# A change to a kernel

A Trainium2 kernel in Tile. Each change is traced through the code before it is run; then its result is given, and at the end why.

## The inputs

From the reference program:

~~~python
D_MODEL = 2048
BATCH = 1
SEQ = 256
DEPTH = 1
NORM_EPS = 1e-5
DILATED_CONFIGS = ((128, 1), (512, 4), (2048, 16))
N_ATTN_GROUPS = 3
ATTN_HEADS_PER_GROUP = 8
ATTN_HEAD_DIM = 128
ATTN_WIDTH = N_ATTN_GROUPS * ATTN_HEADS_PER_GROUP * ATTN_HEAD_DIM
ATTN_OUT_WIDTH = ATTN_HEADS_PER_GROUP * ATTN_HEAD_DIM
ATTN_BLOCK = 128
ROPE_DIMS = ATTN_HEAD_DIM // 4
ROPE_THETA = 500000.0
SSD_INNER = 2 * D_MODEL
SSD_HEAD_DIM = 64
SSD_HEADS = SSD_INNER // SSD_HEAD_DIM
SSD_GROUPS = 8
SSD_HEADS_PER_GROUP = SSD_HEADS // SSD_GROUPS
SSD_STATE = 128
SSD_CONV = 4
SSD_CHUNK = 128
SSD_CONV_CH = SSD_INNER + 2 * SSD_GROUPS * SSD_STATE
N_BRANCHES = 2
SPLIT_SIZES = (ATTN_WIDTH, ATTN_WIDTH, ATTN_WIDTH, ATTN_OUT_WIDTH, SSD_INNER, SSD_CONV_CH, SSD_HEADS, N_BRANCHES * D_MODEL)
D_IN_PROJ = sum(SPLIT_SIZES)
kernel_name = "hybrid_dilated_attn_ssd_gated_block"
_drawn_inputs = setup_inputs
def setup_inputs(seed: int = 0) -> dict:
    key = jax.random.key(seed)
    ks = jax.random.split(key, 16)
    f32 = jnp.float32
    x = jax.random.normal(ks[0], (BATCH, SEQ, D_MODEL), f32)
    positions = (jnp.arange(SEQ, dtype=jnp.int32)[None, :]
                 + jax.random.randint(ks[1], (BATCH, 1), 0, 4096, dtype=jnp.int32))
    norm_w = 1.0 + 0.02 * jax.random.normal(ks[2], (DEPTH, D_MODEL), f32)
    w_in = jax.random.normal(ks[3], (DEPTH, D_MODEL, D_IN_PROJ), f32) * D_MODEL ** -0.5
    conv_w = jax.random.normal(ks[4], (DEPTH, SSD_CONV, SSD_CONV_CH), f32) * SSD_CONV ** -0.5
    conv_b = 0.02 * jax.random.normal(ks[5], (DEPTH, SSD_CONV_CH), f32)
    dt0 = jnp.exp(jax.random.uniform(ks[6], (DEPTH, SSD_HEADS), f32, math.log(1e-3), math.log(1e-1)))
    dt_bias = dt0 + jnp.log(-jnp.expm1(-dt0))
    a_log = jnp.log(jax.random.uniform(ks[7], (DEPTH, SSD_HEADS), f32, 1.0, 16.0))
    d_skip = 1.0 + 0.02 * jax.random.normal(ks[8], (DEPTH, SSD_HEADS), f32)
    ssd_norm_w = 1.0 + 0.02 * jax.random.normal(ks[9], (DEPTH, SSD_INNER), f32)
    w_attn_br = jax.random.normal(ks[10], (DEPTH, ATTN_OUT_WIDTH, D_MODEL), f32) * ATTN_OUT_WIDTH ** -0.5
    w_ssd_br = jax.random.normal(ks[11], (DEPTH, SSD_INNER, D_MODEL), f32) * SSD_INNER ** -0.5
    gate_b = 0.02 * jax.random.normal(ks[12], (DEPTH, N_BRANCHES, D_MODEL), f32)
    w_out = jax.random.normal(ks[13], (DEPTH, D_MODEL, D_MODEL), f32) * D_MODEL ** -0.5
    final_norm_w = 1.0 + 0.02 * jax.random.normal(ks[14], (D_MODEL,), f32)
    return {"x": x, "positions": positions, "norm_w": norm_w, "w_in": w_in, "conv_w": conv_w,
            "conv_b": conv_b, "dt_bias": dt_bias, "a_log": a_log, "d_skip": d_skip,
            "ssd_norm_w": ssd_norm_w, "w_attn_br": w_attn_br, "w_ssd_br": w_ssd_br,
            "gate_b": gate_b, "w_out": w_out, "final_norm_w": final_norm_w}
def setup_inputs(seed=0):
    import zlib
    import numpy as np
    out = dict(_drawn_inputs(seed))
    spreads = {}
    factors = {'norm_w': 3.643,
     'conv_b': 15.256,
     'd_skip': 64.0,
     'ssd_norm_w': 28.891,
     'gate_b': 8.0,
     'final_norm_w': 7.75}
    for name, (base, spread) in spreads.items():
        noise = np.random.default_rng([zlib.crc32(name.encode()), seed]).standard_normal(out[name].shape)
        drawn = base * np.exp(spread * noise) if base else spread * noise
        out[name] = jnp.asarray(drawn.astype(out[name].dtype))
    for name, factor in factors.items():
        out[name] = (out[name] * factor).astype(out[name].dtype)
    return out
~~~

## The kernel

This version passes the check below.

~~~python
import math
from contextlib import ExitStack
import numpy as np
import concourse.bacc as bacc
import concourse.bass as bass
import concourse.tile as tile
from concourse import mybir
from concourse.bass_utils import run_bass_kernel_spmd
from concourse.masks import make_identity
from concourse._compat import with_exitstack
F32 = mybir.dt.float32
FR = mybir.dt.float32r
BF = mybir.dt.bfloat16
I32 = mybir.dt.int32
AF = mybir.ActivationFunctionType
OP = mybir.AluOpType
PSUM = bass.MemoryType.PSUM
P = 128
S = 256
DM = 2048
KT = DM // P
HEADS = 8
NG = 3
HD = 128
GROUPS = 8
GH = 8
SSD_HEADS = GROUPS * GH
ROT = 32
CONV = 4
EPS = 1e-5
SCALE = HD ** -0.5
NEG = -1e30
C1 = 6.28125
C2 = 1.93500518798828125e-3
C3 = 3.0133989639580249786376953125e-07
C4 = 2.0 * math.pi - C1 - C2 - C3
ROUND = 12582912.0
PI_LOW = 3.1415925
HALF = 2048.0
@with_exitstack
def block_kernel(ctx: ExitStack, tc: tile.TileContext, a: dict, out: bass.AP):
    nc = tc.nc
    act, dve, pe, sp, pool = nc.scalar, nc.vector, nc.tensor, nc.sync, nc.gpsimd
    consts = ctx.enter_context(tc.tile_pool(name="consts", bufs=1))
    big = ctx.enter_context(tc.tile_pool(name="big", bufs=1))
    wts = ctx.enter_context(tc.tile_pool(name="wts", bufs=2))
    work = ctx.enter_context(tc.tile_pool(name="work", bufs=1))
    psum = ctx.enter_context(tc.tile_pool(name="psum", bufs=1, space=PSUM))
    cs_dram = nc.dram_tensor("cs_rows", (SSD_HEADS, S), F32, kind="Internal").ap()
    def ps(name, cols, bufs):
        return psum.tile([P, cols], F32, name=name, bufs=bufs)
    def ps_main():
        return ps("mm", 512, 4)
    def ps_tp():
        return ps("tp", 512, 2)
    def ps_o():
        return ps("po", 512, 1)
    def ps_sc():
        return ps("sc", 512, 1)
    def w_tile(name, cols, bufs):
        return work.tile([P, cols], F32, name=name, bufs=bufs)
    def g1():
        return w_tile("g1", 256, 5)
    def s1():
        return w_tile("s1", 256, 3)
    def small(name, eng=pool):
        t = consts.tile(list(a[name].shape), F32, name=name + "_sb")
        eng.dma_start(t, a[name])
        return t
    def every_row(dst, name, eng=pool):
        src = a[name]
        eng.dma_start(dst, bass.AP(tensor=src.tensor, offset=src.offset, ap=[[0, dst.shape[0]], [1, src.shape[1]]]))
    pending = []
    def step(n=2):
        for _ in range(n):
            if pending:
                try:
                    next(pending[0])
                except StopIteration:
                    pending.pop(0)
    def flush():
        while pending:
            step()
    def weights(src):
        cols = src.free_size()
        with tc.high_priority(offset=100000):
            raw = wts.tile([P, 1024], F32, name="raw", bufs=4)
            hi = wts.tile([P, 1024], FR, name="hi", bufs=4)
            lo = wts.tile([P, 1024], FR, name="lo", bufs=4)
            sp.dma_start(raw[:, :cols], src)
            act.copy(hi[:, :cols], raw[:, :cols])
            dve.tensor_sub(lo[:, :cols], raw[:, :cols], hi[:, :cols].bitcast(F32))
        return hi, lo
    def project(src, rhs, n=KT):
        step()
        pt = ps_main()
        for k in range(n):
            if k % 8 == 0:
                hi, lo = weights(src[:, k:k + 8].rearrange("p k c -> p (k c)"))
            w = slice(k % 8 * P, (k % 8 + 1) * P)
            pe.matmul(pt, hi[:, w], rhs[:, k].rearrange("p a t -> p (a t)"), start=k == 0, stop=False)
            pe.matmul(pt[:, :S], lo[:, w], rhs[:, k, 0], start=False, stop=k == n - 1)
        return pt
    def evac(dst, pt, scale=1.0, bias=None):
        tmp = g1()
        if bias is not None:
            act.activation(tmp, pt[:, S:], AF.Identity, bias=bias)
            dve.tensor_add(dst, pt[:, :S], tmp)
        elif scale != 1.0:
            act.mul(tmp, pt[:, S:], scale)
            dve.scalar_tensor_tensor(dst, pt[:, :S], scale, tmp, op0=OP.mult, op1=OP.add)
        else:
            act.copy(tmp, pt[:, S:])
            dve.tensor_add(dst, pt[:, :S], tmp)
    def silu_half(dst, half):
        th = g1()
        act.activation(th, half, AF.Tanh)
        dve.scalar_tensor_tensor(dst, th, 1.0, half, op0=OP.add, op1=OP.mult)
    def split(dst, src):
        act.copy(dst[:, 0], src)
        dve.tensor_sub(dst[:, 1], src, dst[:, 0].bitcast(F32))
    with tc.high_priority(offset=100000):
        nw = small("norm_w", sp)
    ones = consts.tile([P, P], F32, name="ones")
    dve.memset(ones, 1.0)
    ident = consts.tile([P, P], F32, name="ident")
    make_identity(nc, ident)
    xs = big.tile([P, KT, 2, S], FR, name="xs")
    xw = big.tile([P, KT, S], F32, name="xw", tag="ysum")
    xsq = big.tile([P, KT, S], F32, name="xsq", tag="oT")
    xu = big.tile([P, KT, 2, S], FR, name="xu", tag="ym")
    def load_x(i):
        k = slice(2 * i, 2 * i + 2)
        with tc.high_priority(offset=100000):
            sp.dma_start(xw[:, k], a["xT"][:, k])
        act.activation(xsq[:, k], xw[:, k], AF.Square)
        if i:
            pool.tensor_add(xsq[:, 0:2], xsq[:, 0:2], xsq[:, k])
        with tc.high_priority(offset=100000):
            for kk in range(2 * i, 2 * i + 2):
                dve.tensor_scalar(xw[:, kk], xw[:, kk], nw[:, kk:kk + 1], None, op0=OP.mult)
            act.copy(xu[:, k, 0], xw[:, k])
            dve.tensor_sub(xu[:, k, 1], xw[:, k], xu[:, k, 0].bitcast(F32))
    def rsqrt_mean(dst, total, n, tmp, tmp2):
        dve.tensor_scalar(tmp, total, 1.0 / n, EPS, op0=OP.mult, op1=OP.add)
        act.activation(tmp2, tmp, AF.Sqrt)
        dve.reciprocal(dst, tmp2)
        dve.tensor_mul(tmp2, dst, dst)
        dve.tensor_mul(tmp2, tmp2, tmp)
        dve.tensor_scalar(tmp2, tmp2, -0.5, 1.5, op0=OP.mult, op1=OP.add)
        dve.tensor_mul(dst, dst, tmp2)
    H = SSD_HEADS
    NV = NG * HD
    def apart(v):
        return v.rearrange("p (a h) -> p h a", h=2)
    def value_product(src, rhs, n, before=None):
        pv = [ps_main(), ps_main()]
        for kc in range(8):
            if before is not None:
                before(kc)
            hi, lo = weights(src[kc])
            for k in range(2):
                kk = kc * 2 + k
                w = slice(k * n, (k + 1) * n)
                x_hi, x_lo = apart(rhs[:, kk, 0]), apart(rhs[:, kk, 1])
                for t in range(2):
                    pe.matmul(pv[t][:, :n], x_hi[:, t], hi[:, w], start=kk == 0, stop=False)
                    pe.matmul(pv[t][:, :n], x_hi[:, t], lo[:, w], start=False, stop=False)
                    pe.matmul(pv[t][:, :n], x_lo[:, t], hi[:, w], start=False, stop=kk == KT - 1)
        return pv
    def values(pv, scale=1.0):
        v = w_tile("v", 2 * NV, 1).rearrange("p (t c) -> p t c", t=2)
        for t in range(2):
            act.mul(v[:, t], pv[t][:, :NV], scale if isinstance(scale, float) else scale[t])
        return v
    tok = consts.tile([P, 5, H], F32, name="tok")
    dt_b = consts.tile([P, H], F32, name="dt_b")
    every_row(dt_b, "dt_bias")
    a_neg = small("a_log")
    pv0 = value_product(a["w_v0"], xu, NV + H, before=load_x)
    pool.tensor_add(xsq[:, 0], xsq[:, 0], xsq[:, 1])
    tot = ps_o()
    for t in range(2):
        pe.matmul(tot[:, t:t + 1], apart(xsq[:, 0])[:, t], ones[:, :1], start=True, stop=True)
    rcol = work.tile([P, 6], F32, name="rcol")
    rsqrt_mean(rcol[:, 0:2], tot[:, 0:2], DM, rcol[:, 2:4], rcol[:, 4:6])
    rstd_ps = ps_tp()
    for t in range(2):
        pe.matmul(rstd_ps[:, t * P:(t + 1) * P], rcol[:, t:t + 1].to_broadcast([P, P]), ident, start=True, stop=True)
    rstd = w_tile("prev", 512, 1)[:, :S]
    act.copy(apart(rstd), rstd_ps[:, :S].rearrange("p (h a) -> p h a", h=2))
    def normalize():
        for i in range(4):
            k = slice(4 * i, 4 * i + 4)
            dve.tensor_mul(xw[:, k], xw[:, k], rstd[:, None, :].to_broadcast([P, 4, S]))
            act.copy(xs[:, k, 0], xw[:, k])
            dve.tensor_sub(xs[:, k, 1], xw[:, k], xs[:, k, 0].bitcast(F32))
            yield
    v0 = values(pv0, [rcol[:, 0:1], rcol[:, 1:2]])
    xv = w_tile("cb", S, 1)[:, :2 * H]
    for t in range(2):
        dve.scalar_tensor_tensor(xv[:, t * H:(t + 1) * H], pv0[t][:, NV:NV + H], rcol[:, t:t + 1], dt_b,
                                 op0=OP.mult, op1=OP.add)
    oT = big.tile([P, HEADS, 2, S], FR, name="oT", tag="oT")
    def step_sizes():
        scratch = w_tile("eight", GH * S, 1)
        e, r, s2, pol = (scratch[:, i * P:(i + 1) * P] for i in range(4))
        dve.scalar_tensor_tensor(e, xv, -1.0, xv, op0=OP.mult, op1=OP.max)
        act.activation(e, e, AF.Exp, scale=-1.0)
        dve.tensor_scalar(r, e, 2.0, None, op0=OP.add)
        dve.reciprocal(r, r)
        dve.tensor_mul(r, r, e)
        dve.tensor_mul(s2, r, r)
        dve.tensor_scalar(pol, s2, 2.0 / 15.0, None, op0=OP.mult)
        yield
        for n in (13, 11, 9, 7, 5, 3):
            dve.scalar_tensor_tensor(pol, pol, 2.0 / n, s2, op0=OP.add, op1=OP.mult)
        dve.scalar_tensor_tensor(pol, pol, 2.0, r, op0=OP.add, op1=OP.mult)
        dve.scalar_tensor_tensor(e, xv, 0.0, pol, op0=OP.max, op1=OP.add)
        act.activation(a_neg, a_neg, AF.Exp)
        dve.tensor_scalar(a_neg, a_neg, -1.0, None, op0=OP.mult)
        yield
        dp = ps_tp()
        for t in range(2):
            pe.transpose(dp[:H, t * P:(t + 1) * P], e[:, t * H:(t + 1) * H], ident)
        dt, cs, da, ex = (scratch[:H, 768 + i * S:768 + (i + 1) * S] for i in range(4))
        act.copy(apart(dt), dp[:H, :S].rearrange("p (h a) -> p h a", h=2))
        yield
        dve.tensor_scalar(da, dt, a_neg, None, op0=OP.mult)
        for c in range(2):
            ch = slice(c * P, (c + 1) * P)
            dve.tensor_tensor_scan(cs[:, ch], ones[:H], da[:, ch], 0.0, op0=OP.mult, op1=OP.add)
        pool.dma_start(cs_dram, cs)
        act.activation(ex[:, :P], cs[:, :P], AF.Exp, scale=-1.0, bias=cs[:, P - 1:P])
        dve.tensor_mul(ex[:, :P], ex[:, :P], dt[:, :P])
        yield
        t = ps_tp()
        for i, src in enumerate((dt[:, :P], dt[:, P:], cs[:, :P], cs[:, P:], ex[:, :P])):
            pe.transpose(t[:, i * H:(i + 1) * H], src, ident[:H, :H])
        act.copy(tok, t[:, :5 * H].rearrange("p (i h) -> p i h", h=H))
        yield
    freq = small("inv_freq")
    sign = small("sign")
    mask = consts.tile([P, 2 * 512], BF, name="mask")
    mask_f = w_tile("six", 6 * S, 2)[:, :2 * 512]
    pool.dma_start(mask_f, a["mask"])
    act.copy(mask, mask_f)
    tri = small("tri")
    conv_w = small("conv_w")
    conv_b = small("conv_b")
    d_col = small("d_col")
    ssd_nw = small("ssd_norm_w")
    gate_b = small("gate_b")
    act.mul(conv_w, conv_w, 0.5)
    act.mul(conv_b, conv_b, 0.5)
    cosb = consts.tile([ROT, S], F32, name="cosb")
    sinb = consts.tile([ROT, S], F32, name="sinb")
    def angles():
        pi = work.tile([ROT, S], I32, name="pos_i", tag="za")
        every_row(pi, "pos")
        ang, n, nh = (s1()[:ROT] for _ in range(3))
        dve.tensor_copy(ang, pi)
        dve.tensor_scalar(ang, ang, freq, None, op0=OP.mult)
        dve.tensor_scalar(n, ang, 1.0 / (2.0 * math.pi), ROUND, op0=OP.mult, op1=OP.add)
        dve.tensor_scalar(n, n, ROUND, None, op0=OP.subtract)
        dve.tensor_scalar(nh, n, 1.0 / HALF, ROUND, op0=OP.mult, op1=OP.add)
        dve.tensor_scalar(nh, nh, ROUND, HALF, op0=OP.subtract, op1=OP.mult)
        dve.tensor_sub(n, n, nh)
        yield
        for c in (C1, C2, C3, C4):
            dve.scalar_tensor_tensor(ang, nh, -c, ang, op0=OP.mult, op1=OP.add)
            dve.scalar_tensor_tensor(ang, n, -c, ang, op0=OP.mult, op1=OP.add)
        dve.tensor_scalar(ang, ang, PI_LOW, -PI_LOW, op0=OP.min, op1=OP.max)
        act.activation(sinb, ang, AF.Sin)
        act.activation(cosb, ang, AF.Sin, scale=0.5)
        dve.tensor_scalar(sinb, sinb, sign, None, op0=OP.mult)
        dve.tensor_mul(cosb, cosb, cosb)
        dve.tensor_scalar(cosb, cosb, -2.0, 1.0, op0=OP.mult, op1=OP.add)
        yield
    sq_sum = consts.tile([P, S], F32, name="sq_sum")
    def ssd_stream(g):
        xbc = w_tile("six", 6 * S, 2).rearrange("p (i t) -> p i t", t=S)
        for i in range(6):
            ct = g * 4 + i if i < 4 else 32 + (i - 4) * GROUPS + g
            pt = project(a["w_xbc"][ct], xs)
            xc = work.tile([P, S + CONV - 1], F32, name="xc", bufs=2)
            dve.memset(xc[:, :CONV - 1], 0.0)
            evac(xc[:, CONV - 1:], pt)
            acc = g1()
            act.activation(acc, xc[:, CONV - 1:], AF.Identity, bias=conv_b[:, ct:ct + 1],
                           scale=conv_w[:, ct, CONV - 1:CONV])
            for j in range(CONV - 1):
                dve.scalar_tensor_tensor(acc, xc[:, j:j + S], conv_w[:, ct, j:j + 1], acc,
                                         op0=OP.mult, op1=OP.add)
            silu_half(xbc[:, i], acc)
        flush()
        zs = w_tile("four", 4 * S, 1).rearrange("p (i t) -> p i t", t=S)
        for i in range(4):
            pt = project(a["w_z"][8 + g * 4 + i], xs)
            zh = g1()
            evac(zh, pt, scale=0.5)
            silu_half(zs[:, i], zh)
        return xbc, zs
    def ssd_side(g, xbc, zs):
        hs = slice(g * GH, (g + 1) * GH)
        b, c = xbc[:, 4], xbc[:, 5]
        csb = w_tile("eight", GH * S, 1).rearrange("p (j t) -> p j t", t=S)
        pool.dma_start(csb, bass.AP(tensor=cs_dram.tensor, offset=cs_dram.offset + g * GH * S,
                                    ap=[[0, P], [S, GH], [1, S]]))
        cb_ps = ps_o()
        for ch in range(2):
            t = slice(ch * P, (ch + 1) * P)
            pe.matmul(cb_ps[:, t], b[:, t], c[:, t], start=True, stop=True)
        cb = w_tile("cb", S, 1).rearrange("p (c l) -> p c l", c=2)
        dve.tensor_mul(cb, cb_ps[:, :S].rearrange("p (c l) -> p c l", c=2),
                       tri[:, None, :].to_broadcast([P, 2, P]))
        yield
        xdt = w_tile("xdt", 2 * 512, 1).rearrange("p (c f) -> p c f", c=2)
        xw = w_tile("xw", 512, 1)
        heads = lambda v: v.rearrange("p (j e) -> p j e", e=64)
        for ch in range(2):
            t = ps_tp()
            for i in range(4):
                pe.transpose(t[:, i * P:(i + 1) * P], xbc[:, i, ch * P:(ch + 1) * P], ident)
            dve.tensor_mul(heads(xdt[:, ch]), heads(t), tok[:, ch, hs, None].to_broadcast([P, GH, 64]))
            if ch == 0:
                dve.tensor_mul(heads(xw), heads(t), tok[:, 4, hs, None].to_broadcast([P, GH, 64]))
            yield
        t = ps_tp()
        pe.transpose(t[:, :P], b[:, :P], ident)
        bm = s1()[:, :P]
        act.copy(bm, t[:, :P])
        yield
        st = ps_tp()
        pe.matmul(st, bm, xw, start=True, stop=True)
        prev = w_tile("prev", 512, 1)
        act.copy(prev, st)
        cme = w_tile("cme", GH * P, 1).rearrange("p (j l) -> p j l", l=P)
        act.activation(cme, csb[:, :, P:], AF.Exp)
        dve.tensor_mul(cme, cme, c[:, None, P:].to_broadcast([P, GH, P]))
        yield
        for ch in range(2):
            t = slice(ch * P, (ch + 1) * P)
            for j in range(GH):
                dve.tensor_scalar(csb[:, j, t], csb[:, j, t], tok[:, 2 + ch, g * GH + j:g * GH + j + 1], 0.0,
                                  op0=OP.subtract, op1=OP.min)
            act.activation(csb[:, :, t], csb[:, :, t], AF.Exp)
            dve.tensor_mul(csb[:, :, t], csb[:, :, t], cb[:, ch, None, :].to_broadcast([P, GH, P]))
            yield
        for i in range(4):
            y = ps_o() if i % 2 else ps_sc()
            for h in range(2):
                j = 2 * i + h
                e = slice(j * 64, (j + 1) * 64)
                rows = slice(h * 64, (h + 1) * 64)
                pe.matmul(y[rows, :P], xdt[:, 0, e], csb[:, j, :P], start=True, stop=True)
                pe.matmul(y[rows, P:S], xdt[:, 1, e], csb[:, j, P:], start=True, stop=False)
                pe.matmul(y[rows, P:S], prev[:, e], cme[:, j], start=False, stop=True)
            ct = g * 4 + i
            yz = s1()
            dve.scalar_tensor_tensor(yz, xbc[:, i], d_col[:, ct:ct + 1], y[:, :S], op0=OP.mult, op1=OP.add)
            dve.tensor_mul(yz, yz, zs[:, i])
            if ct == 0:
                act.activation(sq_sum, yz, AF.Square)
            else:
                q = s1()
                act.activation(q, yz, AF.Square)
                dve.tensor_add(sq_sum, sq_sum, q)
            dst = ym[:, ct % KT]
            act.mul(dst[:, 0], yz, ssd_nw[:, ct:ct + 1])
            dve.scalar_tensor_tensor(dst[:, 1], yz, ssd_nw[:, ct:ct + 1], dst[:, 0].bitcast(F32),
                                     op0=OP.mult, op1=OP.subtract)
            yield
    swap = [(i + ROT // 2) % ROT for i in range(ROT)]
    def head_stream(h):
        src = xs if h else xu
        qk = w_tile("six", 6 * S, 2).rearrange("p (i t) -> p i t", t=S)
        for g in range(NG):
            for i, base in ((g, 0), (NG + g, NG * HEADS)):
                pt = project(a["w_qk"][base + g * HEADS + h], src)
                dst = qk[:, i].rearrange("p (h a) -> p h a", h=2)
                tmp = g1()
                act.copy(tmp, pt[:, S:])
                if h:
                    dve.tensor_add(dst, apart(pt[:, :S]), apart(tmp))
                else:
                    dve.tensor_add(tmp, pt[:, :S], tmp)
                    dve.tensor_mul(dst, apart(tmp), apart(rstd))
        flush()
        zh = g1()
        evac(zh, project(a["w_z"][h], src), scale=0.5)
        if h == 0:
            dve.tensor_mul(zh, zh, rstd)
        za = w_tile("za", S, 1)
        silu_half(za, zh)
        v = v0 if h == 0 else values(value_product(a["w_v"][h - 1], xs, NV))
        return qk, za, v
    def head_side(h, qk, za, v):
        both = w_tile("eight", GH * S, 1)
        sw = both[:ROT, :6 * S].rearrange("p (i t) -> p i t", t=S)
        rot = qk[:ROT]
        dve.stream_shuffle(sw, rot, swap)
        dve.tensor_mul(sw, sw, sinb[:, None, :].to_broadcast([ROT, 6, S]))
        dve.tensor_mul(rot, rot, cosb[:, None, :].to_broadcast([ROT, 6, S]))
        dve.tensor_add(rot, rot, sw)
        yield
        probs = w_tile("cme", 2 * 512, 1)
        pT = w_tile("xdt", 2 * 512, 1)
        o = ps_o()
        for t in range(2):
            tk = slice(t * P, (t + 1) * P)
            sc = ps_sc()
            pe.matmul(sc[:, :S], qk[:, 0, tk], qk[:, NG], start=True, stop=True)
            for g in (1, 2):
                pe.matmul(sc[:, (g + 1) * P:(g + 2) * P], qk[:, g, tk], qk[:, NG + g, tk], start=True, stop=True)
            p = probs[:, t * 512:(t + 1) * 512]
            st = work.tile([P, 4], F32, name="st", bufs=2)
            dve.tensor_tensor_reduce(p, sc, mask[:, t * 512:(t + 1) * 512], -SCALE, 3e38, op0=OP.add, op1=OP.min,
                                     accum_out=st[:, 0:1])
            act.activation(p, p, AF.Exp, bias=st[:, 0:1], scale=-1.0, accum_out=st[:, 1:2])
            dve.reciprocal(st[:, 2:3], st[:, 1:2])
            dve.tensor_scalar(p, p, st[:, 2:3], None, op0=OP.mult)
            yield
            tp = ps_tp()
            for i in range(4):
                pe.transpose(tp[:, i * P:(i + 1) * P], p[:, i * P:(i + 1) * P], ident)
            pt = pT[:, t * 512:(t + 1) * 512]
            act.copy(pt, tp)
            yield
        for t in range(2):
            for i, (kt, g) in enumerate(((0, 0), (1, 0), (t, 1), (t, 2))):
                pe.matmul(o[:, t * P:(t + 1) * P], v[:, kt, g * HD:(g + 1) * HD],
                          pT[:, t * 512 + i * P:t * 512 + (i + 1) * P], start=i == 0, stop=i == 3)
        oz = s1()
        dve.tensor_mul(apart(oz), o[:, :S].rearrange("p (h a) -> p h a", h=2), apart(za))
        split(oT[:, h], oz)
        yield
    def ssd_project(half):
        for m in range(KT):
            pt = project(a["w_ssd"][half, m], ym)
            tmp = g1()
            act.copy(tmp, pt[:, S:])
            if half:
                dve.tensor_add(ysum[:, m], ysum[:, m], tmp)
                dve.tensor_add(ysum[:, m], ysum[:, m], pt[:, :S])
            else:
                dve.tensor_add(ysum[:, m], pt[:, :S], tmp)
    def run_ssd(g):
        pending.append(ssd_side(g, *ssd_stream(g)))
    def run_head(h):
        pending.append(head_side(h, *head_stream(h)))
    pending += [normalize(), step_sizes(), angles()]
    run_head(0)
    ysum = big.tile([P, KT, S], F32, name="ysum", tag="ysum")
    ym = big.tile([P, KT, 2, S], FR, name="ym", tag="ym")
    for g in range(4):
        run_ssd(g)
    for h in range(1, 4):
        run_head(h)
    ssd_project(0)
    flush()
    for g in range(4, 8):
        run_ssd(g)
    for h in range(4, 8):
        run_head(h)
    flush()
    rs = consts.tile([P, S], F32, name="rs")
    tot2 = ps_o()
    pe.matmul(tot2[:, :S], ones, sq_sum, start=True, stop=True)
    rsqrt_mean(rs, tot2[:, :S], 2 * DM, g1(), g1())
    ssd_project(1)
    for m in range(KT):
        th = []
        for br in range(2):
            i = br * KT + m
            lg = g1()
            evac(lg, project(a["w_gate"][i], xs), bias=gate_b[:, i:i + 1])
            act.activation(lg, lg, AF.Tanh, scale=0.5)
            th.append(lg)
        ya = g1()
        evac(ya, project(a["w_attn"][m], oT, HEADS))
        dve.scalar_tensor_tensor(ya, th[0], 1.0, ya, op0=OP.add, op1=OP.mult)
        ys = ysum[:, m]
        dve.tensor_mul(ys, ys, rs)
        dve.scalar_tensor_tensor(ys, th[1], 1.0, ys, op0=OP.add, op1=OP.mult)
        dve.tensor_add(ya, ya, ys)
        act.mul(ym[:, m, 0], ya, 0.5)
        dve.scalar_tensor_tensor(ym[:, m, 1], ya, 0.5, ym[:, m, 0].bitcast(F32), op0=OP.mult, op1=OP.subtract)
    fw = w_tile("eight", DM, 1)
    every_row(fw, "final_norm_w")
    hres = big.tile([P, 2, DM], F32, name="hres", tag="ysum")
    ss = consts.tile([P, 2, 10], F32, name="ss")
    NB = 5
    edges = [0, 512, 1024, 1536, 1792, 2048]
    def out_block(nb, t, pt, xres):
        cols = slice(edges[nb], edges[nb + 1])
        n = cols.stop - cols.start
        dve.tensor_add(hres[:, t, cols], pt[:, :n], xres[:, t, :n])
        sqt = w_tile("prev", 512, 1)
        act.activation(sqt[:, :n], hres[:, t, cols], AF.Square, accum_out=ss[:, t, nb:nb + 1])
        dve.tensor_mul(hres[:, t, cols], hres[:, t, cols], fw[:, cols])
    def out_norm(t):
        rsqrt_mean(ss[:, t, 6:7], ss[:, t, 5:6], DM, ss[:, t, 7:8], ss[:, t, 8:9])
        for i in range(4):
            cols = slice(i * 512, (i + 1) * 512)
            if i % 2:
                act.mul(hres[:, t, cols], hres[:, t, cols], ss[:, t, 6:7])
            else:
                dve.tensor_scalar(hres[:, t, cols], hres[:, t, cols], ss[:, t, 6:7], None, op0=OP.mult)
            sp.dma_start(out[t * P:(t + 1) * P, cols], hres[:, t, cols])
    def residual(nb):
        n = edges[nb + 1] - edges[nb]
        xres = w_tile("cme", 4 * S, 1).rearrange("p (t c) -> p t c", t=2)
        pool.dma_start(xres[:, :, :n], a["x"].rearrange("(t p) d -> p t d", p=P)[:, :, edges[nb]:edges[nb + 1]])
        return xres
    for nb in range(NB - 1):
        n = edges[nb + 1] - edges[nb]
        xres = residual(nb)
        po = [ps_main(), ps_main()]
        per = 1024 // n
        for kk in range(KT):
            if kk % per == 0:
                hi, lo = weights(a[f"w_out{nb}"][kk // per])
            w = slice(kk % per * n, (kk % per + 1) * n)
            for t in range(2):
                tk = slice(t * P, (t + 1) * P)
                pe.matmul(po[t][:, :n], ym[:, kk, 0, tk], hi[:, w], start=kk == 0, stop=False)
                pe.matmul(po[t][:, :n], ym[:, kk, 0, tk], lo[:, w], start=False, stop=False)
                pe.matmul(po[t][:, :n], ym[:, kk, 1, tk], hi[:, w], start=False, stop=kk == KT - 1)
        for t in range(2):
            out_block(nb, t, po[t], xres)
    nb = NB - 1
    n = edges[nb + 1] - edges[nb]
    xres = residual(nb)
    wl = big.tile([P, 2, KT, n], FR, name="wl", tag="xs")
    for i in range(4):
        raw = wts.tile([P, 1024], F32, name="raw", bufs=4)
        sp.dma_start(raw, a[f"w_out{nb}"][i])
        k = slice(4 * i, 4 * i + 4)
        r3 = raw.rearrange("p (k c) -> p k c", k=4)
        act.copy(wl[:, 0, k], r3)
        dve.tensor_sub(wl[:, 1, k], r3, wl[:, 0, k].bitcast(F32))
    for t in range(2):
        tk = slice(t * P, (t + 1) * P)
        pt = ps_main()
        for kk in range(KT):
            pe.matmul(pt[:, :n], ym[:, kk, 0, tk], wl[:, 0, kk], start=kk == 0, stop=False)
            pe.matmul(pt[:, :n], ym[:, kk, 0, tk], wl[:, 1, kk], start=False, stop=False)
            pe.matmul(pt[:, :n], ym[:, kk, 1, tk], wl[:, 0, kk], start=False, stop=kk == KT - 1)
        out_block(nb, t, pt, xres)
        dve.tensor_reduce(ss[:, t, 5:6], ss[:, t, :NB], axis=mybir.AxisListType.X, op=OP.add)
        out_norm(t)
def layouts(x, positions, norm_w, w_in, conv_w, conv_b, dt_bias, a_log, d_skip, ssd_norm_w,
            w_attn_br, w_ssd_br, gate_b, w_out, final_norm_w):
    c = np.ascontiguousarray
    x, w = np.asarray(x)[0], np.asarray(w_in)[0]
    def blocks(cols):
        return c(cols.reshape(KT, P, -1, P).transpose(2, 1, 0, 3))
    sizes = (3072, 3072, 3072, 1024, 4096, 6144, SSD_HEADS, 2 * DM)
    q0, k0, v0, za0, zs0, xbc0, dt0, g0 = np.cumsum((0,) + sizes[:-1]).tolist()
    wv = w[:, v0:za0].reshape(8, 2, P, NG, HEADS, HD).transpose(4, 0, 2, 1, 3, 5).reshape(HEADS, 8, P, 2, NG * HD)
    wdt = w[:, dt0:g0].reshape(8, 2, P, SSD_HEADS).transpose(0, 2, 1, 3)
    def per_channel(v):
        return c(np.asarray(v).reshape(-1, P).T)
    key = np.arange(P)
    order = np.arange(S).reshape(-1, 2).T.reshape(-1)
    def mask(half):
        t = order[half * P:(half + 1) * P]
        d = t[:, None] - order[None, :]
        e = t[:, None] - t[None, :]
        rows = [np.where((d >= 0) & (d <= 128), 0.0, NEG)]
        rows += [np.where((e >= 0) & (e % dil == 0), 0.0, NEG) for dil in (4, 16)]
        return np.concatenate(rows, 1).astype(np.float32)
    half = ROT // 2
    freq = (500000.0 ** (-np.arange(half) / half)).astype(np.float32)
    wo = np.asarray(w_out)[0]
    edges = [0, 512, 1024, 1536, 1792, 2048]
    blocks_out = {}
    for i in range(5):
        n = edges[i + 1] - edges[i]
        blocks_out[f"w_out{i}"] = c(wo[:, edges[i]:edges[i + 1]].reshape(-1, 1024 // n, P, n).transpose(0, 2, 1, 3)
                                    .reshape(-1, P, 1024))
    return {
        **blocks_out,
        "xT": c(x.T.reshape(KT, P, S).transpose(1, 0, 2)),
        "x": c(x),
        "pos": c(np.asarray(positions).reshape(1, S)[:, order]),
        "norm_w": per_channel(np.asarray(norm_w)[0]),
        "w_qk": blocks(w[:, q0:v0]),
        "w_v0": c(np.concatenate([wv[0], wdt], -1).reshape(8, P, -1)),
        "w_v": c(wv[1:].reshape(HEADS - 1, 8, P, -1)),
        "w_z": blocks(w[:, za0:xbc0]),
        "w_xbc": blocks(w[:, xbc0:dt0]),
        "w_gate": blocks(w[:, g0:]),
        "conv_w": c(np.asarray(conv_w)[0].reshape(CONV, -1, P).transpose(2, 1, 0)),
        "conv_b": per_channel(np.asarray(conv_b)[0]),
        "dt_bias": np.asarray(dt_bias).reshape(1, -1),
        "a_log": np.asarray(a_log).reshape(-1, 1),
        "d_col": per_channel(np.repeat(np.asarray(d_skip)[0], 64)),
        "ssd_norm_w": per_channel(np.asarray(ssd_norm_w)[0]),
        "w_attn": c(np.asarray(w_attn_br)[0].reshape(HEADS, P, KT, P).transpose(2, 1, 0, 3)),
        "w_ssd": c(np.asarray(w_ssd_br)[0].reshape(2, KT, P, KT, P).transpose(0, 3, 2, 1, 4)),
        "gate_b": per_channel(np.asarray(gate_b)[0]),
        "final_norm_w": np.asarray(final_norm_w).reshape(1, DM),
        "tri": (key[None, :] >= key[:, None]).astype(np.float32),
        "mask": np.concatenate([mask(0), mask(1)], 1),
        "inv_freq": np.concatenate([freq, freq])[:, None].astype(np.float32),
        "sign": np.repeat(np.array([-1.0, 1.0], np.float32), half)[:, None],
    }
def build(arrays):
    nc = bacc.Bacc("TRN2", target_bir_lowering=False, num_devices=1)
    a = {n: nc.dram_tensor(n, v.shape, mybir.dt.from_np(v.dtype), kind="ExternalInput").ap()
         for n, v in arrays.items()}
    out = nc.dram_tensor("out", (S, DM), F32, kind="ExternalOutput").ap()
    with tile.TileContext(nc) as tc:
        block_kernel(tc, a, out)
    return nc
def kernel(**inputs):
    arrays = layouts(**inputs)
    nc = build(arrays)
    r = run_bass_kernel_spmd(nc, [arrays], core_ids=[0])
    return np.asarray(r.results[0]["out"]).reshape(1, S, DM)
~~~

## The check

Each version is built for the chip and then run in the instruction-level simulator with its race detector on. The run must end, and the outputs must be finite and agree with the reference within bounds. A version can fail by a data race, a semaphore race, a deadlock, NaN or inf, wrong values, a read of memory that it has not written, or a refusal by the build. The simulator fills memory that was never written with NaN and refuses most reads of bytes that still belong to an earlier tile. Tile gives a tile its slot at its first write; tiles of one tag take their slots in the order in which the code first writes them, while other ready work may be reordered; a deadlock over slots is found when the kernel is built. The race detector takes semaphore waits and drains, with what follows from them, as order. Queue order serves between TensorE's matmuls and transposes, except in the row-tile case below; on another engine it does not order a compute instruction's write after an earlier compute instruction's read, whatever the distance. It also counts as data races, when nothing orders them, two engines on one PSUM bank and 32-partition quadrant, reads included; two matmuls from different row tiles of one tiling mode into one bank and quadrant; and two Pool instructions in which different Q7 cores both read or both write the same 16 partitions, the cores being counted from each operand's start partition. A wait on an engine's compute instruction covers its earlier compute instructions. Most reads of SBUF or PSUM bytes last written under another tensor's name are refused, padding included.

## Change 1, to the kernel above

~~~diff
--- before.py
+++ after.py
@@ -197,7 +197,7 @@
             dve.tensor_sub(xs[:, k, 1], xw[:, k], xs[:, k, 0].bitcast(F32))
             yield
     v0 = values(pv0, [rcol[:, 0:1], rcol[:, 1:2]])
-    xv = w_tile("cb", S, 1)[:, :2 * H]
+    xv = w_tile("cb", S + P, 1)[:, :2 * H]
     for t in range(2):
         dve.scalar_tensor_tensor(xv[:, t * H:(t + 1) * H], pv0[t][:, NV:NV + H], rcol[:, t:t + 1], dt_b,
                                  op0=OP.mult, op1=OP.add)
@@ -231,11 +231,12 @@
             ch = slice(c * P, (c + 1) * P)
             dve.tensor_tensor_scan(cs[:, ch], ones[:H], da[:, ch], 0.0, op0=OP.mult, op1=OP.add)
         pool.dma_start(cs_dram, cs)
-        act.activation(ex[:, :P], cs[:, :P], AF.Exp, scale=-1.0, bias=cs[:, P - 1:P])
-        dve.tensor_mul(ex[:, :P], ex[:, :P], dt[:, :P])
+        dve.tensor_scalar(ex[:, :P], cs[:, :P], -1.0, cs[:, P - 1:P], op0=OP.mult, op1=OP.add)
+        neg = da
+        dve.tensor_scalar(neg, cs, -1.0, None, op0=OP.mult)
         yield
         t = ps_tp()
-        for i, src in enumerate((dt[:, :P], dt[:, P:], cs[:, :P], cs[:, P:], ex[:, :P])):
+        for i, src in enumerate((dt[:, :P], dt[:, P:], neg[:, :P], neg[:, P:], ex[:, :P])):
             pe.transpose(t[:, i * H:(i + 1) * H], src, ident[:H, :H])
         act.copy(tok, t[:, :5 * H].rearrange("p (i h) -> p i h", h=H))
         yield
@@ -308,44 +309,28 @@
         pool.dma_start(csb, bass.AP(tensor=cs_dram.tensor, offset=cs_dram.offset + g * GH * S,
                                     ap=[[0, P], [S, GH], [1, S]]))
         cb_ps = ps_o()
-        for ch in range(2):
-            t = slice(ch * P, (ch + 1) * P)
-            pe.matmul(cb_ps[:, t], b[:, t], c[:, t], start=True, stop=True)
-        cb = w_tile("cb", S, 1).rearrange("p (c l) -> p c l", c=2)
-        dve.tensor_mul(cb, cb_ps[:, :S].rearrange("p (c l) -> p c l", c=2),
-                       tri[:, None, :].to_broadcast([P, 2, P]))
+        pe.matmul(cb_ps[:, :S], b[:, :P], c, start=True, stop=True)
+        pe.matmul(cb_ps[:, S:S + P], b[:, P:], c[:, P:], start=True, stop=True)
+        cb = w_tile("cb", S + P, 1)
+        dve.tensor_mul(cb[:, :P], cb_ps[:, :P], tri)
+        dve.tensor_mul(cb[:, S:], cb_ps[:, S:S + P], tri)
+        act.copy(cb[:, P:S], cb_ps[:, P:S])
         yield
         xdt = w_tile("xdt", 2 * 512, 1).rearrange("p (c f) -> p c f", c=2)
-        xw = w_tile("xw", 512, 1)
         heads = lambda v: v.rearrange("p (j e) -> p j e", e=64)
         for ch in range(2):
             t = ps_tp()
             for i in range(4):
                 pe.transpose(t[:, i * P:(i + 1) * P], xbc[:, i, ch * P:(ch + 1) * P], ident)
             dve.tensor_mul(heads(xdt[:, ch]), heads(t), tok[:, ch, hs, None].to_broadcast([P, GH, 64]))
-            if ch == 0:
-                dve.tensor_mul(heads(xw), heads(t), tok[:, 4, hs, None].to_broadcast([P, GH, 64]))
             yield
-        t = ps_tp()
-        pe.transpose(t[:, :P], b[:, :P], ident)
-        bm = s1()[:, :P]
-        act.copy(bm, t[:, :P])
-        yield
-        st = ps_tp()
-        pe.matmul(st, bm, xw, start=True, stop=True)
-        prev = w_tile("prev", 512, 1)
-        act.copy(prev, st)
-        cme = w_tile("cme", GH * P, 1).rearrange("p (j l) -> p j l", l=P)
-        act.activation(cme, csb[:, :, P:], AF.Exp)
-        dve.tensor_mul(cme, cme, c[:, None, P:].to_broadcast([P, GH, P]))
-        yield
-        for ch in range(2):
-            t = slice(ch * P, (ch + 1) * P)
+        m1 = w_tile("cme", GH * P, 1).rearrange("p (j l) -> p j l", l=P)
+        for dst, src, col, lo in ((m1, csb[:, :, P:], 3, S), (csb[:, :, :P], csb[:, :, :P], 2, 0),
+                                  (csb[:, :, P:], csb[:, :, P:], 4, P)):
             for j in range(GH):
-                dve.tensor_scalar(csb[:, j, t], csb[:, j, t], tok[:, 2 + ch, g * GH + j:g * GH + j + 1], 0.0,
-                                  op0=OP.subtract, op1=OP.min)
-            act.activation(csb[:, :, t], csb[:, :, t], AF.Exp)
-            dve.tensor_mul(csb[:, :, t], csb[:, :, t], cb[:, ch, None, :].to_broadcast([P, GH, P]))
+                act.activation(dst[:, j], src[:, j], AF.Exp, bias=tok[:, col, g * GH + j:g * GH + j + 1])
+            dve.scalar_tensor_tensor(dst, dst, 1.0, cb[:, None, lo:lo + P].to_broadcast([P, GH, P]),
+                                     op0=OP.min, op1=OP.mult)
             yield
         for i in range(4):
             y = ps_o() if i % 2 else ps_sc()
@@ -353,9 +338,8 @@
                 j = 2 * i + h
                 e = slice(j * 64, (j + 1) * 64)
                 rows = slice(h * 64, (h + 1) * 64)
-                pe.matmul(y[rows, :P], xdt[:, 0, e], csb[:, j, :P], start=True, stop=True)
-                pe.matmul(y[rows, P:S], xdt[:, 1, e], csb[:, j, P:], start=True, stop=False)
-                pe.matmul(y[rows, P:S], prev[:, e], cme[:, j], start=False, stop=True)
+                pe.matmul(y[rows, :S], xdt[:, 0, e], csb[:, j], start=True, stop=False)
+                pe.matmul(y[rows, P:S], xdt[:, 1, e], m1[:, j], start=False, stop=True)
             ct = g * 4 + i
             yz = s1()
             dve.scalar_tensor_tensor(yz, xbc[:, i], d_col[:, ct:ct + 1], y[:, :S], op0=OP.mult, op1=OP.add)
~~~

### Trace

1. The hunks, in order.
- Hunk 1: `xv` takes a tile of tag "cb" with 384 columns instead of 256; the view stays `[:, :2 * H]`.
- Hunk 2: in `step_sizes`, `ex[:, :P]` becomes `cs[:, P-1] - cs` on VectorE, without Exp and without `dt`; `neg` reuses the bytes of `da`; `tok` rows 2 and 3 hold `-cs`, row 4 holds the new `ex`.
- Hunk 3a: `cb_ps` (tag "po") gets two matmuls, columns 0:256 and 256:384; `cb` is 384 wide, written by two VectorE products and one ScalarE copy.
- Hunk 3b: `xw`, `bm`, `st`, `prev` and the old `cme` go, with two uses of "tp". `m1` takes tag "cme". Three passes of eight Exp with a bias from `tok`, each followed by a min and a product.
- Hunk 4: two matmuls per head into `y` instead of three.

2. Space and slots. Tag "cb" grows from 1024 to 1536 bytes per partition; tag "xw" (2048 bytes) disappears from `work`. The total falls. PSUM stays 4 + 2 + 1 + 1 = 8 banks; 384 fp32 columns fit the 512 of "po". Could `cb` or `m1` block on a slot? `xv` is last read in `step_sizes`, which is finished before the `flush()` in `head_stream(0)`, and so before any `ssd_side`. The earlier holder of "cme" is `probs` or the previous `m1`, and `pending` runs one generator at a time, so all its readers are written earlier. Tag "prev" now holds `rstd` until `sqt`, long after its last read in `head_stream(0)`. No cycle forms.

3. Hunk 2. `scratch[:H]` columns: `dt` 768:1024, `cs` 1024:1280, `da` 1280:1536, `ex` 1536:1792. `dve.tensor_scalar(neg, cs, -1.0, None, op0=OP.mult)` overwrites 1280:1536 after the two scans read them. Queue order alone does not order that write, but both are accesses of one tile, `scratch`, and Tile derives a wait from the tile's access history. The new `tensor_scalar` for `ex` has one immediate and one fp32 pointer scalar, `cs[:, P - 1:P]`, on partitions 0 to 63 like its input. The five transposes read `dt`, `neg` and `ex[:, :P]`, all written above them. Nothing unwritten is read.

4. Hunk 3a. `pe.matmul(cb_ps[:, :S], b[:, :P], c, ...)` puts B0[s]·C[l] at partition s, column l in 0:256; the second puts B1[s]·C1[l] in 256:384. The second `start=True` clears bits, not data, and nothing accumulates afterwards. Do VectorE and ScalarE collide on the bank? `dve.tensor_mul(cb[:, S:], ...)` and `act.copy(cb[:, P:S], cb_ps[:, P:S])` read one PSUM tile; Tile serializes two engines on one bank within a tensor, which closes it. `cb` columns 0:128, 128:256 and 256:384 each have a writer before the first read. `tri[s, l]` is 1 for l ≥ s, so blocks 0:128 and 256:384 are zero for l < s.

5. Removed block. Its waits guarded `bm`, `st`, `prev` and `xw`, which have no remaining reader. The yields drop from 11 to 10; six projections give 12 steps, and `flush()` covers the rest before "eight", "four" or `ym` are reused.

6. Hunk 3b, order. For g = 0:
- pass 1: `m1[:, j] = exp(cs1[l] - cs1[s])`, bias `tok[:, 3, j]`, times `cb[:, 256:384]`;
- pass 2: `csb[:, j, :P] = exp(cs0[l] - cs0[s])`, bias row 2, times `cb[:, 0:128]`;
- pass 3: `csb[:, j, P:] = exp(cs1[l] + cs0[127] - cs0[s])`, bias row 4, times `cb[:, 128:256]`.
Pass 3 overwrites what pass 1 read, and comes after it in the code; the write-after-read on ScalarE lies inside tile `csb` and gets its wait from Tile. For g = 7, j = 7 the bias column is 63, the last of 64. All 1024 columns of `m1` are written before the in-place VectorE read.

7. Hunk 4. For h = 0, `y[0:64, :S]` opens with `start=True`, and `y[0:64, P:S]` adds where the bits were just set. For h = 1 the rows are 64:128, quadrants 2 and 3. The Trainium skill, "PSUM — Partial Sum Buffer", states that a first matmul clears bits only on the quadrants it writes, so the groups are independent. Columns 128:256 receive the chunk-0 term, with `dt` already in `xdt[:, 0]`, plus the chunk-1 term: the same sum as before, where `prev` and `cme` formed the chunk-0 term. The algebra holds.

8. The range of the Exp argument. The old code clamped first: `op0=OP.subtract, op1=OP.min` against 0.0, then Exp. The new code runs Exp first and clamps afterwards at 1.0. `cs` falls along l, since `da = dt * a_neg` is negative. In passes 1 and 2, entries with l < s have argument `cs[l] - cs[s]` > 0, largest at l = 0, s = 127: the sum of 127 values of dt·|a|. Does it pass ln(3.4e38) ≈ 88.7?
- `norm_w` is scaled by 3.643, so the projection in `xv` has standard deviation about 3.64.
- Median head: dt0 = 0.01, bias about -4.6; the mean softplus is about 0.25; |a| about 8.5; 127 × 0.25 × 8.5 ≈ 270.
- Strong head: dt0 = 0.1, bias about -2.25; mean about 0.75; |a| = 16; about 1500.
Both are far above 88.7, so most of the 64 heads overflow, group 0 among them. The Trainium skill, "ScalarE activation tables: per-element evaluation and per-set limits", says inputs above the high threshold take a saturation cubic and does not give its value for Exp; fp32 evaluation of exp(270) gives +inf. `act.activation(dst[:, j], src[:, j], AF.Exp, bias=...)` thus writes inf into `m1` in pass 1 of g = 0, and the VectorE instruction reads it. Pass 3 has a non-positive argument and stays in range.

9. Does the inf reach the output? `op0=OP.min` with 1.0 comes before `op1=OP.mult`: min(inf, 1) = 1, and 1 × 0 = 0 in the masked positions. No inf × 0 arises, so the matmul operands in step 7 are finite and correct. The inf exists only in `m1` and `csb` between the ScalarE write and the VectorE read. The simulator's test of intermediate values is not among the printed lines; the list of failures counts inf met on the way.

10. Weighing. Steps 2 to 7 close on space, slots, order, banks and algebra. Step 8 finds an inf that is certain on every schedule, first in `m1` of group 0. Step 9 shows it is removed one instruction later, so a run that looked only at `out` would pass, with `op0=OP.min` as the closing line. Since non-finite values on the way count, the forecast is a stop at the overflowing Exp output or at its first read.

Verdict before the run: it produces NaN or inf (chance of passing: 33 in 100).

### Result

The version produced NaN or inf.

~~~text
NonfiniteError: dt.float32@eight_1371_set:[[2048, 128], [1, 128]]_acted has 5828 nonfinite elements, 35.5712890625%
~~~

## Why change 1 failed

Another version passed the same check. Against the failing version:

~~~diff
--- before.py
+++ after.py
@@ -232,11 +232,9 @@
             dve.tensor_tensor_scan(cs[:, ch], ones[:H], da[:, ch], 0.0, op0=OP.mult, op1=OP.add)
         pool.dma_start(cs_dram, cs)
         dve.tensor_scalar(ex[:, :P], cs[:, :P], -1.0, cs[:, P - 1:P], op0=OP.mult, op1=OP.add)
-        neg = da
-        dve.tensor_scalar(neg, cs, -1.0, None, op0=OP.mult)
         yield
         t = ps_tp()
-        for i, src in enumerate((dt[:, :P], dt[:, P:], neg[:, :P], neg[:, P:], ex[:, :P])):
+        for i, src in enumerate((dt[:, :P], dt[:, P:], cs[:, :P], cs[:, P:], ex[:, :P])):
             pe.transpose(t[:, i * H:(i + 1) * H], src, ident[:H, :H])
         act.copy(tok, t[:, :5 * H].rearrange("p (i h) -> p i h", h=H))
         yield
@@ -328,9 +326,14 @@
         for dst, src, col, lo in ((m1, csb[:, :, P:], 3, S), (csb[:, :, :P], csb[:, :, :P], 2, 0),
                                   (csb[:, :, P:], csb[:, :, P:], 4, P)):
             for j in range(GH):
-                act.activation(dst[:, j], src[:, j], AF.Exp, bias=tok[:, col, g * GH + j:g * GH + j + 1])
-            dve.scalar_tensor_tensor(dst, dst, 1.0, cb[:, None, lo:lo + P].to_broadcast([P, GH, P]),
-                                     op0=OP.min, op1=OP.mult)
+                bias = tok[:, col, g * GH + j:g * GH + j + 1]
+                if col == 4:
+                    act.activation(dst[:, j], src[:, j], AF.Exp, bias=bias)
+                else:
+                    act.activation(dst[:, j], src[:, j], AF.Relu, bias=bias, scale=-1.0)
+            if col != 4:
+                act.activation(dst, dst, AF.Exp, scale=-1.0)
+            dve.tensor_mul(dst, dst, cb[:, None, lo:lo + P].to_broadcast([P, GH, P]))
             yield
         for i in range(4):
             y = ps_o() if i % 2 else ps_sc()
~~~

The change moves the clamp from before the exponential to after it. The original kernel ran `op0=OP.subtract, op1=OP.min` against 0.0 and then Exp, so the argument never exceeded 0. The new `act.activation(dst[:, j], src[:, j], AF.Exp, bias=...)` evaluates `cs[l] - cs[s]` unclamped. As `cs` falls along l, the argument is positive for l < s, on 8128 of 16384 entries (49.6%). It overflows fp32 above 88.7. The message counts 5828 of 16384, or 35.57%, in one `[128, 128]` block of tile "eight", which is `csb`. The rule comes from the message: a non-finite activation result stops the run at once, before `op0=OP.min` can remove it. "eight" is the source in all three passes and the destination in the last two; pass 1 is likely, because it runs first.

The repair clamps first: `AF.Relu` with `scale=-1.0` and bias `+cs[s]` (hence `cs` instead of `neg` in `tok`) gives max(cs[s] - cs[l], 0), and Exp with `scale=-1.0` then lies in [0, 1]. That cures the overflow itself. On paper the failing version's min turns the inf into 1 before the product with `cb`, whose masked entries `tri` has already set to 0. For the chip, the Trainium skill, "ScalarE activation tables: per-element evaluation and per-set limits", names a saturation cubic without giving its value for Exp, so harm is unsettled (not run).

The trace in hindsight. Step 8 decided it: Exp now runs before the clamp, and arguments for l < s reach hundreds. Its "first in `m1` of group 0" (step 10) is not confirmed: the message names a tile of tag "eight", that is `csb`, either as the source of pass 1 or as the destination of pass 2. Step 9 rested on an unprinted test of intermediate values; the result settles that an inf from an activation stops the run, although `op0=OP.min` would have removed it next. Step 8's claim that the `col == 4` pass stays in range agrees with the passing version, which keeps that plain Exp. No second fault was named.

To carry over. When a change folds a subtraction into the bias of an Exp and moves the clamp after it, compute the largest argument over the masked entries too, with the input scale factors applied. An argument above about 88.7 overflows fp32, and the simulator refused that inf here although a later min would have hidden it.
